# A change to a kernel

A Trainium2 kernel in raw Bass. Each change is traced through the code before it is run; then its result is given, and at the end why.

## The inputs

From the reference program:

~~~python
D_MODEL = 1024
BATCH = 1
SEQ = 512
DEPTH = 1
GRID_W = 64
CTX_LEN = 256
HEAD_DIM = 64
NA_WIDTH = D_MODEL // 2
NA_HEADS = NA_WIDTH // HEAD_DIM
NA_WIN_ROWS = 8
NA_WIN_COLS = 16
LRU_WIDTH = D_MODEL - NA_WIDTH
LRU_BLOCKS = 8
LRU_BLOCK = LRU_WIDTH // LRU_BLOCKS
CONV_W = 4
CONV_LEFT = (CONV_W - 1) // 2
LRU_C = 8.0
MIX_WIDTH = NA_WIDTH + LRU_WIDTH
IN_COLS = 3 * NA_WIDTH + 2 * LRU_WIDTH
SPLITS = (NA_WIDTH, 2 * NA_WIDTH, 3 * NA_WIDTH, 3 * NA_WIDTH + LRU_WIDTH)
N_EXPERTS = 16
N_GROUPS = 4
EXPERTS_PER_GROUP = N_EXPERTS // N_GROUPS
TOP_K = 2
EXPERT_FF = D_MODEL // 2
N_MOD = 6
ATTN_SCALE = HEAD_DIM ** -0.5
EPS = 1e-6
NEG_INF = -1e30
kernel_name = "hybrid_natten_rglru_groupmoe_dit"
~~~

The reference program's inputs, by name, type and shape:

~~~text
x: float32 [1, 512, 1024]
c: float32 [1, 1024]
ctx: float32 [1, 256, 1024]
c_ctx: float32 [1024]
w_mod: float32 [1, 1024, 6144]
b_mod: float32 [1, 6144]
norm_mix: float32 [1, 1024]
norm_ffn: float32 [1, 1024]
w_in: float32 [1, 1024, 2560]
w_out: float32 [1, 1024, 1024]
q_gain: float32 [1, 64]
k_gain: float32 [1, 64]
na_bias: float32 [1, 8, 15, 31]
conv_w: float32 [1, 4, 512]
conv_b: float32 [1, 512]
lru_w_r: float32 [1, 2, 8, 64, 64]
lru_b_r: float32 [1, 2, 512]
lru_w_i: float32 [1, 2, 8, 64, 64]
lru_b_i: float32 [1, 2, 512]
lru_lambda: float32 [1, 2, 512]
router_w: float32 [1024, 16]
router_b: float32 [16]
exp_w1: float32 [1, 16, 1024, 512]
exp_w3: float32 [1, 16, 1024, 512]
exp_w2: float32 [1, 16, 512, 1024]
~~~

## The kernel

This version passes the check below. Parts that the changes do not touch are left out, as marked.

~~~python
import concourse.bass as bass
from concourse import mybir
from contextlib import ExitStack
F32 = mybir.dt.float32
F32R = mybir.dt.float32r
I32 = mybir.dt.int32
U32 = mybir.dt.uint32
ALU = mybir.AluOpType
ACT = mybir.ActivationFunctionType
AX = mybir.AxisListType
P = 128
D = 1024
KD = D // P
T = 512
C = 256
NT = T // P
# ... lines 17 to 19 left out
HD = 64
H = 8
# ... lines 22 to 25 left out
MW = W // P
NE = 16
NG = 4
EG = NE // NG
# ... lines 30 to 39 left out
R = 32
CB = P // R
QD = D // CB
MAXT = 60
ORDER = [EG * (i % NG) + i // NG for i in range(NE)]
# ... lines 45 to 48 left out
C_BMOD, C_NMIX, C_NFFN, C_CW, C_CB, C_BR, C_BI, C_LAM, C_C, C_CC, C_QG, C_KG, NCOL = (
    0, 48, 56, 64, 80, 84, 92, 100, 108, 116, 124, 125, 126)
def build(nc, x, c, ctx_in, c_ctx, w_mod, b_mod, norm_mix, norm_ffn, w_in, w_out, q_gain, k_gain, na_bias,
# ... lines 52 to 59 left out
    with ctx:
        def sb(name, shape, dt=F32):
            return ctx.enter_context(nc.sbuf_tensor(name, shape, dt))
        def sem(name):
            return ctx.enter_context(nc.semaphore(name))
# ... lines 65 to 68 left out
        pre, pre_at = placed("pre", 22560, [P, 22560])
# ... lines 70 to 73 left out
        acct = sb("acct", [P, 512])
        ident = sb("ident", [P, P])
        ones = sb("ones", [P, P])
# ... lines 77 to 79 left out
        a1 = sb("a1", [P, KD, 2])
        ab2 = sb("ab2", [P, 2, KD])
        lam = sb("lam", [P, 6, 8])
        half_b = sb("half_b", [P, 16])
        small = sb("small", [P, 64])
        rsum = sb("rsum", [P, 3, 32])
        mx = sb("mx", [P, 3, 4])
        rw = sb("rw", [P, KD, NE])
        rb = sb("rb", [P, NE])
        epsc = sb("epsc", [P, 1])
        pts = [acct[:, :], pre[:, 21504:21504 + 512]]
        xs = pre[:, 0:6144].rearrange("p (j d) -> p j d", j=NT + NC)
        bm = pre[:, 0:6144].rearrange("p (v h k) -> p v h k", v=3, h=H)
        qT = pre[:, 6144:8192].rearrange("p (m t) -> p m t", m=MW)
        kT = pre[:, 8192:11264].rearrange("p (m t) -> p m t", m=MW)
        V = pre[:, 11264:15872].rearrange("p (j d) -> p j d", j=9)
        bias_raw = pre[:, 11264:11264 + H * BROW].rearrange("p (h k) -> p h k", h=H)
        gate_w = pre[:, 13568:15616].rearrange("p (g n) -> p g n", g=16)
        uc = pre[:, 15872:15872 + MW * 772].rearrange("p (m t) -> p m t", m=MW)
        LT0 = 15872 + MW * 772
        l_t, l_i, l_q, l_a = (pre[:, LT0 + 772 * n:LT0 + 772 * n + UO] for n in range(4))
        l_h = pre[:, LT0 + 772 * 4:LT0 + 772 * 4 + T]
        rows = pre[0:NCOL, LT0:LT0 + P]
        hxT = hx[:, :].rearrange("p (k t) -> p k t", k=KD)
        x2 = hx[:, 0:4096].rearrange("p (j d) -> p j d", j=NT)
# ... lines 105 to 109 left out
        mod_row = pre[:, 6144:8192]
        row_sum = small[:, 32:34]
        ffn_row = small[:, 36:60].rearrange("p (z k) -> p z k", z=3)
        hsum = sb("hsum", [P, 2, 2, H])
        ytmp = pre[:, 15872:15872 + 512]
        sq_out = pre[:, 20480:20480 + D]
        xn = pre[:, 0:4096].rearrange("p (b d) -> p b d", b=NT)
        h2T = pre[:, 13312:15360].rearrange("p (b k t) -> p b k t", b=2, k=KD)
        rt = pre[:, 12288:14336]
        xg = [pre[:, 20480:20736], hx[:, 4608:4864], hx[:, 5504:5760], hx[:, 5760:6016]]
        xm = pre[:, 20736:20992]
        hsT = pre[:, 20992:21248]
        esil = pre[:, 21248:21376]
        eact = pre[:, 21376:21504]
# ... lines 124 to 129 stand in the diff
        tile_n, row_n = sb("tile_n", [P, 2, NT]), sb("row_n", [P, 2, NT])
        cnt_id = sb("cnt_id", [P, P], I32)[:]
        sel_m = rt[:, 256:256 + NT * NE]
        before = rt[:, 1200:1200 + (NT + 1) * NE]
        oh_row = h2T[:, 1, 0:2, :].rearrange("p k t -> p (k t)").rearrange("p (n r) -> p n r", r=R)
        oh_tile = pre[:, 14592:14592 + 8 * MAXT].rearrange("p (b n) -> p b n", b=8)
        oh_val = pre[:, 15424:15424 + 16 * MAXT].rearrange("p (b n) -> p b n", b=8)
# ... lines 137 to 150 left out
        B = [ctx.enter_context(nc.psum_tensor(f"bank{i}", [P, 512], F32)) for i in range(8)]
        names = """pool_step slots_turned vz tr_ev2 xn_out1 rows_in ident_s consts_ready cols_ps cols_ready cs_ready
            ssq_ready srt_ready xn_ready tr_ps tr_ev mod_ps mod_ev rows2_ps hx_ready lam_ready u_ps
            u_ev conv_done g_ps g_ev macc red_ps red_ev gbc_ps gbc_ev gate_ps gate_a gate_i gate_t
            gate_q lru_free lru_done kq_ps kq_sq kq_ss kq_rt kq_ev kq_t kq_done v_ps v_ev vodd_in
            tab_z tab_in raw_in bm_ready sc_ps sc_max prob_ready prob_done pt_ps pt_ev o_ps ot_ev
            xr_in y_ps x2_ready sq2 rt2 xn2_ready h2_ps h2_ev lg_ps aff_ready dch ach pch gw_z gw_in
# ... lines 158 to 164 stand in the diff
         gate_ps, gate_a, gate_i, gate_t, gate_q, lru_free, lru_done, kq_ps, kq_sq, kq_ss, kq_rt, kq_ev,
         kq_t, kq_done, v_ps, v_ev, vodd_in, tab_z, tab_in, raw_in, bm_ready, sc_ps, sc_max, prob_ready,
         prob_done, pt_ps, pt_ev, o_ps, ot_ev, xr_in, y_ps, x2_ready, sq2, rt2, xn2_ready, h2_ps, h2_ev,
# ... lines 168 to 174 stand in the diff
        psem = [sem(f"mod_piece{i}") for i in range(2)]
        wsem = [sem(f"chunk_in{i}") for i in range(NSLOT)]
        csem = [sem(f"expert_chunk{i}") for i in range(11)]
        def cols(w, n0, n=512):
            return w[:, n0:n0 + n].rearrange("(k p) n -> p k n", p=P)
# ... lines 180 to 186 stand in the diff
        param_rows = [(r0, n, src.rearrange("(a b) -> a b", b=P)) for r0, n, src in (
            (C_BMOD, 48, b_mod[0]), (C_NMIX, 8, norm_mix[0]), (C_NFFN, 8, norm_ffn[0]), (C_CB, 4, conv_b[0]),
            (C_C, 8, c[0]), (C_CC, 8, c_ctx))]
        param_rows += [(r0, n, src.rearrange("k (a b) -> (k a) b", b=P)) for r0, n, src in (
# ... lines 191 to 201 left out
        def chunk(name):
            s_, val = place[name]
            return ring[:, s_, :].rearrange("p (k n) -> p k n", k=KD), wsem[s_], val
        PW = 256
        NP = 4 * D // PW
        def piece(i):
            return ring[:, 3, 2048 * (i % 2):2048 * (i % 2 + 1)].rearrange("p (k n) -> p k n", k=KD)
        homes = [pre[:, 4 * CH:5 * CH], ring[:, 1, :], ring[:, 3, :], pre[:, CH:2 * CH],
                 pre[:, 2 * CH:3 * CH], ring[:, 0, :], ring[:, 2, :], mixf, pre[:, 0:CH], hx[:, 0:CH],
                 pre[:, 3 * CH:4 * CH]]
        NH = len(homes)
        landed_at, landed_sum = [], [0] * NH
        for n in range(3 * NE):
            landed_sum[n % NH] += 16 if n % 3 == 2 else 32
            landed_at.append(landed_sum[n % NH])
        def chunk13(e, part):
            return homes[(3 * e + part) % NH].rearrange("p (w k n) -> p k w n", k=4, w=2)
        def chunk2(e):
            return homes[(3 * e + 2) % NH].rearrange("p (k n) -> p k n", k=4)
        H_, Y_ = B[2], B[5]
        def halves(*parts):
            n = parts[0].shape[1] // 2
            return [[part[:, n * z:n * (z + 1), :] for part in parts] for z in range(2)]
        v_gate = [gate_w[:, g, :] for g in range(16)]
        y_mm = []
        for j in range(NT):
            y_mm += [(j, hf, k) for hf in range(2) for k in range(MW, KD)]
            y_mm += [(j, hf, k) for k in range(MW) for hf in range(2)]
        NPAIR, NA = NT * MW, NT * H
        SB = ((0, 1), (3, 4))
        y_share = (3, 3, 4, 2, 2, 2) + (4,) * 10 + (6,)
        y_at = [sum(y_share[:i + 1]) for i in range(NPAIR + 1)]
        block = ctx.enter_context(nc.Block())
        @block.sync
        def _(sp):
            for r0, n, src in param_rows[5:]:
                sp.dma_start(pre[r0:r0 + n, LT0:LT0 + P], src).then_inc(rows_in, 16)
# ... lines 239 to 249 left out
            for i, (name, src, s_, free) in enumerate(stream):
# ... lines 251 to 256 left out
                sp.dma_start(ring[:, s_, :].rearrange("p (k n) -> p k n", k=KD), src).then_inc(wsem[s_], 16)
            pieces(12, NP)
            def fetch(n):
                e, part = n // 3, n % 3
# ... lines 261 to 268 stand in the diff
            sp.wait_ge(lru_done, MW)
            fetch(0)
            sp.wait_ge(v_ps, NT + NC)
            fetch(1)
            sp.wait_ge(macc, NP)
            fetch(2)
            sp.wait_ge(sc_max, 2 * NPAIR)
            sp.wait_ge(sc_ps, 2 * NPAIR)
            fetch(3)
            fetch(4)
            sp.wait_ge(y_ps, 2 * NT)
            for n in range(5, 8):
# ... lines 281 to 288 stand in the diff
            fetch(10)
            sp.wait_ge(plan_in, 1)
            for n in range(NH, 3 * NE):
                e, part = (n - NH) // 3, (n - NH) % 3
                if part == 0 or n == NH:
                    after = sp.value_load(plan[0:1, NE + ORDER[e + 1]:NE + ORDER[e + 1] + 1], min_val=2, max_val=MAXT)
                sp.wait_ge((half_ps, h_ps, yt_ps)[part], after)
                fetch(n)
# ... lines 297 to 300 left out
            for j in range(NT):
                sp.dma_start(out_cols[QC * j:QC * (j + 1)],
                             acc_dram[T * j:T * (j + 1), :].rearrange("(c r q) n -> c r (q n)", r=GR, q=CB)).then_inc(
# ... lines 304 to 306 left out
        def _(pool):
            g = nc.gpsimd
            link_n = [0]
            def link(ins):
                link_n[0] += 1
                ins.then_inc(pch, 1)
                pool.wait_ge(pch, link_n[0])
            link(g.memset(ident[:], 0.0))
            g.affine_select(out=ident[:], in_=ident[:], compare_op=ALU.not_equal, fill=1.0, base=0,
                            pattern=[[-1, P]], channel_multiplier=1).then_inc(ident_s, 1)
            g.memset(ones[:], 1.0).then_inc(consts_ready, 1)
# ... lines 318 to 327 left out
            g.memset(pre[:, 13568:15616], 0.0).then_inc(gw_z, 1)
# ... lines 329 to 333 left out
            for d in range(2):
                for gi, w in enumerate((lru_w_r, lru_w_i)):
                    for q in range(2):
                        g.dma_start(pre[HD * q:HD * (q + 1), 13568:15616].rearrange(
                            "p (d g m n) -> p d g m n", d=2, g=2, m=MW)[:, d, gi, :, HD * q:HD * (q + 1)],
# ... lines 339 to 343 left out
            g.dma_start(l_i[0:H, 0:TR * TC], na_bias[0].rearrange("h a b -> h (a b)")).then_inc(tab_z, 16)
            pool.wait_ge(tab_z, 16)
            link(g.tensor_copy(l_q[0:H, 0:TR * TC], l_i[0:H, 0:TR * TC][:, ::-1]))
# ... lines 347 to 354 stand in the diff
            for h in range(H):
                g.dma_start(bias_raw[:, h, :], bass.AP(tensor=table.tensor, offset=PAD - QC + TR * TC * h,
                                                       ap=[[1, QC], [TC, GR], [1, BROW]])).then_inc(raw_in, 16)
            pool.wait_ge(raw_in, 16 * H)
            pool.wait_ge(tr_ps, 2 * KD)
            for v, q0 in enumerate((0, QC, GW - QC)):
                k0 = (KCOL0[0], KCOL0[1], KCOL0[3])[v]
                off = QC + k0 - q0
                def view(h, j0, j1):
                    a = bias_raw[:, h, BROW - 1 - off - j0:BROW - off - j0]
                    return bass.AP(tensor=a.tensor, offset=a.offset, ap=[list(a.ap[0]), [-TC, GR], [-1, j1 - j0]])
                for h in range(H):
# ... lines 367 to 374 left out
                    elif v == 1:
# ... lines 376 to 389 left out
            g.dma_start(V[0:HD, 6:9, :], V[HD:P, 0:3, :]).then_inc(vodd_in, 16)
            g.dma_start(V[HD:P, 6:9, :], V[0:HD, 1:4, :]).then_inc(vodd_in, 16)
# ... lines 392 to 395 left out
            for j in range(NT):
                pool.wait_ge(xn2_ready, j + 1)
                g.dma_start(xn_dram[T * j:T * (j + 1), :].rearrange("(p q) n -> p (q n)", q=CB),
                            xn[:, j, :]).then_inc((xn_out, xn_out1)[j % 2], 16)
            g.dma_start(xn_dram[TRASH:TRASH + 4 * P, :].rearrange("(p q) n -> p (q n)", q=CB), xn[:, 0, :]).then_inc(
                xn_out, 16)
            pool.wait_ge(x2_ready, 2 * NT)
            for j in range(NT):
                g.dma_start(acc_dram[T * j:T * (j + 1), :].rearrange("(p q) n -> p (q n)", q=CB),
                            x2[:, j, :]).then_inc(acc_in, 16)
            g.dma_start(acc_dram[TRASH:TRASH + 4 * P, :].rearrange("(p q) n -> p (q n)", q=CB), x2[:, 0, :]).then_inc(
# ... lines 407 to 409 left out
            pool.wait_ge(lane_set, CB)
            g.tensor_tensor(pad_row, pad_row, lane4[:].to_broadcast([P, 64]), ALU.subtract).then_inc(pad_ready, 1)
# ... lines 412 to 456 left out
        def _(act):
            a = nc.scalar
            for r0, n, src in param_rows[:5]:
                act.dma_start(pre[r0:r0 + n, LT0:LT0 + P], src).then_inc(rows_in, 16)
            for r0, src in ((C_QG, q_gain), (C_KG, k_gain)):
                for q in range(2):
                    act.dma_start(pre[r0:r0 + 1, LT0 + HD * q:LT0 + HD * (q + 1)], src).then_inc(rows_in, 16)
# ... lines 464 to 467 left out
            a.activation(lam[:, 1, :], lam[:, 0, :], ACT.Exp, scale=-1.0).then_inc(lam_ready, 1)
            for j in range(NT + NC):
                act.wait_ge(xsem[j], 16)
                a.activation(hx[:, D * j:D * (j + 1)], xs[:, j, :], ACT.Square, accum_out=small[:, j:j + 1]).then_inc(ssq_ready, 1)
            act.wait_ge(ssq_ready, NT + NC)
            act.wait_ge(consts_ready, 3)
            a.activation(small[:, 8:8 + NT + NC], small[:, 0:NT + NC], ACT.Sqrt, scale=1.0 / D,
                         bias=epsc[:]).then_inc(srt_ready, 1)
            def mod_rows(n):
                act.wait_ge(mod_ps, n + 1)
                a.activation(mod_row[:, 512 * n:512 * (n + 1)], B[6][:, :], ACT.Copy).then_inc(mod_ev, 1)
            mod_rows(0)
            for k in range(KD):
                act.wait_ge(tr_ps, 2 * k + 2)
                a.activation(hxT[:, k, T:T + C], B[(2 * k + 1) % 6][:, 0:C], ACT.Copy).then_inc(tr_ev, 1)
            def context_rows(half):
                act.wait_ge(scale_ready, half + 1)
                for k in range(4 * half, 4 * half + 4):
                    a.activation(hxT[:, k, T:T + C], hxT[:, k, T:T + C], ACT.Identity, scale=a1[:, k, 1:2],
                                 bias=mod1[:, 8 * half + k % 4, 1:2]).then_inc(hc_ready, 1)
            mod_rows(1)
            act.wait_ge(tr_ev, KD)
# ... lines 490 to 493 left out
            for m in range(MW):
# ... lines 495 to 499 left out
                a.activation(uraw[:, m % 2, 1 + C + 3:1 + C + 3 + T].rearrange("p (r c) -> p c r", c=GW),
                             B[2 * (m % 3)][:, :].rearrange("p (c r) -> p c r", r=GR), ACT.Copy).then_inc(u_ev, 1)
                a.activation(uraw[:, m % 2, 1:1 + C], B[2 * (m % 3) + 1][:, 0:C], ACT.Copy).then_inc(u_ev, 1)
# ... lines 503 to 505 left out
            def gate(n):
# ... lines 507 to 514 left out
                a.activation(l_t[:, XO:XO + T], B[0][:, :], ACT.Tanh, scale=0.5,
                             bias=half_b[:, cr:cr + 1]).then_inc(ach, 1)
                a.activation(l_t[:, 0:C], B[2][:, 0:C], ACT.Tanh, scale=0.5, bias=half_b[:, cr:cr + 1]).then_inc(ach, 1)
                if n:
                    act.wait_ge(lru_free, n)
                a.activation(l_i[:, XO:XO + T], B[1][:, :], ACT.Tanh, scale=0.5,
                             bias=half_b[:, 8 + cr:9 + cr]).then_inc(ach, 1)
                a.activation(l_i[:, 0:C], B[2][:, C:2 * C], ACT.Tanh, scale=0.5,
                             bias=half_b[:, 8 + cr:9 + cr]).then_inc(gate_i, 1)
                act.wait_ge(ach, 3 * (n + 1))
                for lo, hi in ((0, C), (XO, XO + T)):
                    a.activation(l_a[:, lo:hi], l_t[:, lo:hi], ACT.Exp, scale=lam[:, 2, cr:cr + 1],
                                 bias=lam[:, 2, cr:cr + 1]).then_inc(gate_a, 1)
                act.wait_ge(gate_a, 2 * (n + 1))
                for lo, hi in ((0, C), (XO, XO + T)):
                    a.activation(l_t[:, lo:hi], l_t[:, lo:hi], ACT.Tanh, scale=lam[:, 4, cr:cr + 1],
                                 bias=lam[:, 4, cr:cr + 1]).then_inc(gate_t, 1)
# ... lines 532 to 542 left out
            def kq_root(i):
# ... lines 544 to 546 left out
                a.activation(hsum[:, i % 2, 1, :], hsum[:, i % 2, 0, :], ACT.Sqrt, scale=1.0 / HD,
                             bias=epsc[:]).then_inc(kq_rt, 1)
            for i in range(NKQ + NT + NC):
# ... lines 550 to 561 left out
                a.activation(V[:, j, :], B[VB[j]][:, :], ACT.Copy).then_inc(v_ev, 1)
            def probs(p, z):
# ... lines 564 to 566 left out
                a.activation(prob[:, b, 0:256], prob[:, b, 0:256], ACT.Exp,
                             bias=mx[:, 2, b:b + 1], accum_out=rsum[:, 0, i:i + 1]).then_inc(prob_ready, 1)
                a.activation(prob[:, b, 256:512], B[bank][:, 256:512], ACT.Exp, bias=mx[:, 2, b:b + 1],
                             accum_out=rsum[:, 1, i:i + 1]).then_inc(prob_ready, 1)
            def pt_copy(p, z):
                act.wait_ge(pt_ps, 2 * p + z + 1)
                if p:
                    act.wait_ge(o_ps, p)
                a.activation(pts[z], B[5][:, :], ACT.Copy).then_inc(pt_ev, 1)
            def square2(j):
                act.wait_ge(x2_ready, 2 * (j + 1))
                if j:
                    act.wait_ge(sq2, j)
                a.activation(sq_out, x2[:, j, :], ACT.Square, accum_out=small[:, 20 + j:21 + j]).then_inc(sq2, 1)
            def root2(j0, j1):
                act.wait_ge(sq2, j1)
                a.activation(small[:, 24 + j0:24 + j1], small[:, 20 + j0:20 + j1], ACT.Sqrt, scale=1.0 / D,
                             bias=epsc[:]).then_inc(rt2, 1)
            for i in range(NPAIR + 1):
                for z in range(2):
                    if i >= 1:
# ... lines 588 to 613 stand in the diff
                a.activation(esil, H_[:, 0:P], ACT.Silu).then_inc(sil_ready, 1)
            def gather_index(h, i):
                act.wait_ge(xg_in[i], 16 * h)
                act.wait_ge(rows_taken, 4 * h + i - 3)
                a.activation(cur_g[i][:], slot_tok[:, bass.ds(4 * h + i, 1)], ACT.Copy).then_inc(cur_g_ready, 1)
            def scatter_index(h, i):
                if not isinstance(h, int) or h:
                    act.wait_ge(y_in[i], 16 * h)
                a.activation(cur_s[i][:], slot_tok[:, bass.ds(4 * h + i, 1)], ACT.Copy).then_inc(cur_s_ready, 1)
# ... lines 623 to 626 left out
            def activation(gt):
                if not isinstance(gt, int) or gt:
                    act.wait_ge(act_ready, gt)
                gate_half(gt)
# ... lines 631 to 652 left out
        def _(dve):
            v = nc.vector
            link_n = [0]
            def link(ins):
                link_n[0] += 1
                ins.then_inc(dch, 1)
                dve.wait_ge(dch, link_n[0])
            for q in range(CB):
                v.memset(lane4[R * q:R * (q + 1), :], float(q - CB)).then_inc(lane_set, 1)
# ... lines 662 to 666 left out
            v.tensor_reduce(row_sum, ident[:].rearrange("p (q r) -> p r q", q=4)[:, 0:2, :], AX.X,
                            ALU.add).then_inc(row_sum_ready, 1)
# ... lines 669 to 692 left out
            for j in range(NT + NC):
                v.tensor_scalar(xs[:, j, :], xs[:, j, :], small[:, 8 + j:9 + j], None, ALU.mult).then_inc(xn_ready, 1)
# ... lines 695 to 697 left out
            dve.wait_ge(tr_ev2, KD)
            for half in range(2):
                dve.wait_ge(rows2_ps, half + 1)
                part, aa = mod1[:, 8 * half:8 * half + 8, :], a1[:, 4 * half:4 * half + 4, :]
                bias = col[:, C_BMOD:C_BMOD + 16].rearrange("p (z h k) -> p h z k", z=2, h=2)[:, half]
# ... lines 703 to 707 left out
                v.tensor_tensor(aa, aa, gain, ALU.mult).then_inc(scale_ready, 1)
                dve.wait_ge(scale_ready, half + 1)
# ... lines 710 to 712 left out
            def mod_piece(n):
                src = piece(n)
# ... lines 715 to 721 left out
                else:
                    dst = acct[:, PW * (n % 2):PW * (n % 2 + 1)]
                    if n > 4 and n % 2 == 0:
                        dve.wait_ge(red_ps, n // 2 - 2)
                for k in range(KD):
                    if k == 0 and quarter in (1, 2):
                        ins = v.tensor_scalar(dst, src[:, k, :], cs[:, k, 0:1], None, ALU.mult)
                    else:
                        ins = v.scalar_tensor_tensor(out=dst, in0=src[:, k, :], scalar=cs[:, k, 0:1], in1=dst,
                                                     op0=ALU.mult, op1=ALU.add)
                    if k < KD - 1:
# ... lines 733 to 746 left out
                        link(ins)
                    else:
                        ins.then_inc(conv_done, 1)
            def reduced(n):
# ... lines 751 to 759 stand in the diff
                v.tensor_scalar(dst[:, :, P * j:P * (j + 1)], B[5 + i % 2][:, :].rearrange("p (m t) -> p m t", m=MW),
                                gain, None, ALU.mult).then_inc(kq_done, 1)
            def kq_sums(i):
                dve.wait_ge(kq_sq, i + 1)
                v.tensor_reduce(hsum[:, i % 2, 0, :], qsq[:, i % 2, :].rearrange("p (h d) -> p h d", h=H), AX.X,
                                ALU.add).then_inc(kq_ss, 1)
            def kq_norm(i):
                b = i % 2
                dve.wait_ge(kq_rt, i + 1)
                link(v.reciprocal(hsum[:, b, 1, :], hsum[:, b, 1, :]))
                if i >= 2:
                    dve.wait_ge(kq_t, i - 1)
                v.tensor_tensor(knat[:, b, :].rearrange("p (h d) -> p h d", h=H),
                                B[3 + b][:, :].rearrange("p (h d) -> p h d", h=H),
                                hsum[:, b, 1, :].unsqueeze(2).to_broadcast([P, H, HD]), ALU.mult).then_inc(kq_ev, 1)
            steps = {"p": mod_piece, "c": conv, "r": reduced, "s": kq_sums, "n": kq_norm}
            for what in "c0 p0 p1 c1 p2 p3 c2 p4 p5 c3 r0 s0 p6 n0 p7 s1 n1 p8 r1 p9".split():
# ... lines 777 to 830 left out
                v.tensor_copy(dst[:, 512 * (i % 2):512 * (i % 2 + 1)], B[GB[i]][:, :]).then_inc(gbc_ev, 1)
            broadcast_row(0)
            broadcast_row(1)
# ... lines 834 to 839 stand in the diff
                bank = SB[p % 2][z]
                var = (0, 1, 1, 2)[t]
                if p == 0:
# ... lines 843 to 847 left out
                link(v.tensor_reduce(mx[:, 0, b:b + 1], prob[:, b, 0:256], AX.X, ALU.max))
                link(v.tensor_reduce(mx[:, 1, b:b + 1], B[bank][:, 256:512], AX.X, ALU.max))
                v.tensor_scalar(mx[:, 2, b:b + 1], mx[:, 0, b:b + 1], mx[:, 1, b:b + 1], -1.0, ALU.max,
                                ALU.mult).then_inc(sc_max, 1)
            def prob_norm(p):
# ... lines 853 to 855 left out
                link(v.reciprocal(rsum[:, 2, sl], rsum[:, 2, sl]))
                for z in range(2):
                    b = 2 * (p % 2) + z
                    v.tensor_scalar(prob[:, b, :], prob[:, b, :], rsum[:, 2, 2 * p + z:2 * p + z + 1], None,
                                    ALU.mult).then_inc(prob_done, 1)
            def out_rows(p):
                t, m = p // MW, p % MW
                dve.wait_ge(o_ps, p + 1)
                v.tensor_copy(mix[:, m, P * t:P * (t + 1)], B[6][:, P * m:P * (m + 1)]).then_inc(ot_ev, 1)
            def residual(n):
# ... lines 866 to 869 left out
                else:
                    dve.wait_ge(x2_ready, n)
                dve.wait_ge(y_ps, n + 1)
                link(v.tensor_tensor(ytmp, B[YB[hf]][:, :], gax[:, 512 * hf:512 * (hf + 1)], ALU.mult))
# ... lines 874 to 892 stand in the diff
                if i >= 2:
                    out_rows(i - 2)
                if i < NPAIR:
# ... lines 896 to 899 left out
                if i == NPAIR - 1:
                    roots_in(1, 0, 2)
                    normalise(0)
# ... lines 903 to 917 stand in the diff
                return rt[:, 64 * n:64 * n + NT * w].rearrange("p (j e) -> p j e", j=NT)
            def bc(a2, w):
                return a2.to_broadcast([P, NT, w])
# ... lines 921 to 923 left out
            m1 = rt[:, 960:960 + NT].unsqueeze(2)
            m2 = rt[:, 968:968 + NT].unsqueeze(2)
            upto, ntile, basev, halves_n = (counts[:, n, :] for n in range(4))
            wk = [rt[:, 1100 + 8 * n:1100 + 8 * n + 2 * NT].rearrange("p (k j) -> p k j", k=2) for n in range(4)]
# ... lines 928 to 934 left out
            def first_max(src, rev, dst, w):
                link(v.tensor_reduce(m1, src, AX.X, ALU.max))
                link(v.tensor_tensor(dst, src, bc(m1, w), ALU.is_equal))
                link(v.tensor_tensor(dst, dst, rev, ALU.mult))
# ... lines 939 to 945 stand in the diff
            link(v.tensor_tensor(hv, s4[:, :, 0:2], s4[:, :, 2:4], ALU.max))
            link(v.tensor_tensor(lv, s4[:, :, 0:2], s4[:, :, 2:4], ALU.min))
            g1, g2 = (h2v[:, :, n] for n in range(2))
# ... lines 949 to 956 left out
            gmb = gmask.rearrange("p j g -> p (j g)").unsqueeze(2).to_broadcast([P, NT * NG, EG])
# ... lines 958 to 973 left out
            oh_both = rt[:, 2 * NTE:4 * NTE].rearrange("p (k j e) -> p k j e", k=2, j=NT)
            picked = rt[:, 5 * NTE:7 * NTE].rearrange("p (k j e) -> p k j e", k=2, j=NT)
            def both(a, w):
                return a.unsqueeze(1).to_broadcast([P, 2, NT, w])
            link(v.tensor_tensor(picked, oh_both, both(aff, NE), ALU.mult))
            link(v.tensor_reduce(wk[0], picked, AX.X, ALU.add))
            link(v.tensor_tensor(wk[2][:, 0, :], wk[0][:, 0, :], wk[0][:, 1, :], ALU.add))
            link(v.reciprocal(wk[2][:, 0, :], wk[2][:, 0, :]))
# ... lines 982 to 1003 left out
            def match(dst, numbers, n0, n1, w):
                return v.tensor_tensor(dst[:, n0:n1, :], cnt_row[:, 0:w].unsqueeze(1).to_broadcast([P, n1 - n0, w]),
                                       numbers[:, n0:n1].unsqueeze(2).to_broadcast([P, n1 - n0, w]), ALU.is_equal)
            link(match(oh_tile, tile_f, 0, 2 * NT, MAXT))
            v.tensor_tensor(oh_val[:, :, 0:MAXT].rearrange("p (k j) n -> p k j n", k=2),
                            oh_tile.rearrange("p (k j) n -> p k j n", k=2),
                            both(tok_f[:].unsqueeze(2).to_broadcast([P, NT, MAXT]), MAXT),
                            ALU.mult).then_inc(oh_ready, 1)
            v.tensor_tensor(oh_val[:, :, MAXT:2 * MAXT], oh_tile,
                            gatew[:].rearrange("p k j -> p (k j)").unsqueeze(2).to_broadcast([P, 2 * NT, MAXT]),
# ... lines 1014 to 1029 left out
            link(v.scalar_tensor_tensor(out=idx_f, in0=found, scalar=float(CB), in1=idx_f, op0=ALU.mult, op1=ALU.add))
# ... lines 1031 to 1034 left out
            def wide(z):
                return ab2[:, z, :].unsqueeze(2).to_broadcast([P, KD, R])
            def blocks(ap):
                return ap.rearrange("p (b t) -> p b t", b=KD)
            def take_rows(h, i):
                n = 4 * h + i
# ... lines 1041 to 1047 stand in the diff
                if not isinstance(n, int) or n:
                    dve.wait_ge(h_ps, n)
                dve.wait_ge(xm_scaled, n + 1)
                v.tensor_tensor(blocks(hsT), blocks(xm), wide(1), ALU.add).then_inc(hs_ready, 1)
            def gated(n):
# ... lines 1053 to 1055 left out
                v.tensor_tensor(eact, esil, H_[:, P:2 * P], ALU.mult).then_inc(act_ready, 1)
                if not isinstance(n, int) or n:
                    dve.wait_ge(yt_ps, n)
                dve.wait_ge(act_ready, n + 1)
# ... lines 1060 to 1101 left out
        def _(pe):
            te = nc.tensor
# ... lines 1104 to 1106 left out
            te.transpose(B[7][:, 0:NCOL], rows, ident[0:NCOL, 0:NCOL]).then_inc(cols_ps, 1)
# ... lines 1108 to 1132 left out
            pe.wait_ge(row_sum_ready, 1)
            def turn_rows_of_mod(half):
                for n in range(8 * half, 8 * half + 8):
                    if n % 4 == 0:
                        pe.wait_ge(mod_ev, n // 4 + 1)
                    ins = te.matmul(B[7][:, 2 * n:2 * n + 2], mod_row[:, P * n:P * (n + 1)], row_sum, start=True,
                                    stop=True)
                ins.then_inc(rows2_ps, 1)
            def project_u(slot, m, half):
                for lo, n, rows_done in ((0, T, hx_ready), (T, C, hc_ready)):
                    bank = 2 * (m % 3) + (lo > 0)
                    for k in range(4 * half, 4 * half + 4):
                        pe.wait_ge(rows_done, k + 1)
                        ins = te.matmul(B[bank][:, 0:n], slot[:, k, P * m:P * (m + 1)], hxT[:, k, lo:lo + n],
                                        start=(k == 0), stop=(k == KD - 1))
                    if half:
                        ins.then_inc(u_ps, 1)
            def project_g(slot, m):
                for k in range(KD):
                    ins = te.matmul(B[4 + m % 2][:, :], slot[:, k, P * m:P * (m + 1)], hxT[:, k, 0:T], start=(k == 0),
                                    stop=(k == KD - 1))
# ... lines 1154 to 1166 left out
            pe.wait_ge(u_ev, 2)
            project_u(slot, 3, 0)
            project_u(slot, 3, 1)
            def reduce_mod(n):
# ... lines 1171 to 1180 stand in the diff
            slot, s, val = chunk("g")
            pe.wait_ge(s, val)
            for m in range(MW):
                if m == 0:
# ... lines 1185 to 1188 left out
            def gates(n):
# ... lines 1190 to 1197 left out
                te.matmul(B[0][:, :], wr, uc[:, m, XO:XO + T], start=True, stop=True)
                te.matmul(B[1][:, :], wi_, uc[:, m, XO:XO + T], start=True, stop=True)
                te.matmul(B[2][:, 0:C], wr, uc[:, m, 0:C], start=True, stop=True)
                te.matmul(B[2][:, C:2 * C], wi_, uc[:, m, 0:C], start=True, stop=True).then_inc(gate_ps, 1)
            def kq_turn(i):
# ... lines 1203 to 1205 left out
                for m in range(MW):
                    ins = te.transpose(B[5 + i % 2][:, P * m:P * (m + 1)], knat[:, i % 2, P * m:P * (m + 1)], ident[:])
                ins.then_inc(kq_t, 1)
            def tokens(slot, j, bank, done):
                for k in range(KD):
                    ins = te.matmul(B[bank][:, :], hxT[:, k, P * j:P * (j + 1)], slot[:, k, :], start=(k == 0),
                                    stop=(k == KD - 1))
                ins.then_inc(done, 1)
            def broadcast_row(i):
                src = (gax, gfx)[i // 2]
                te.matmul(B[GB[i]][:, :], ones[:], src[:, 512 * (i % 2):512 * (i % 2 + 1)], start=True,
# ... lines 1217 to 1268 left out
            def turn_probs(p, z):
                b = 2 * (p % 2) + z
                pe.wait_ge(prob_done, 2 * p + z + 1)
                if p or z:
                    pe.wait_ge(pt_ev, 2 * p + z)
                for q in range(4):
                    ins = te.transpose(B[5][:, P * q:P * (q + 1)], prob[:, b, P * q:P * (q + 1)], ident[:])
                ins.then_inc(pt_ps, 1)
            def values(p):
                t, m = p // MW, p % MW
                pe.wait_ge(pt_ev, 2 * p + 2)
                if p == MW:
                    pe.wait_ge(vodd_in, 32)
                if p:
                    pe.wait_ge(ot_ev, p)
                chunks = ((0, 1), (6, 7), (7, 8), (2, 3))[t] + (4, 5)
                for q in range(4):
                    for z in range(2):
                        ins = te.matmul(B[6][HD * z:HD * (z + 1), P * m:P * (m + 1)],
                                        V[:, chunks[q], HD * (2 * m + z):HD * (2 * m + z + 1)],
                                        pts[z][:, P * q:P * (q + 1)], start=(q == 0), stop=(q == 3))
                ins.then_inc(o_ps, 1)
            out_at = [chunk(f"o{hf}") for hf in range(2)]
            def project_out(n):
                j, hf, k = y_mm[n]
                if n == 0:
                    pe.wait_ge(lru_done, MW)
                    pe.wait_ge(red_ev, 4)
                if j == 0 and k == MW:
                    pe.wait_ge(*out_at[hf][1:])
                if k == MW and j:
                    pe.wait_ge(x2_ready, 2 * (j - 1) + hf + 1)
                if k < MW and hf == 0:
                    pe.wait_ge(ot_ev, MW * j + k + 1)
                ins = te.matmul(B[YB[hf]][:, :], mix[:, k, P * j:P * (j + 1)], out_at[hf][0][:, k, :], start=(k == MW),
# ... lines 1304 to 1309 stand in the diff
                    scores(i)
                for z in range(2):
                    if i >= 1:
                        turn_probs(i - 1, z)
                    for n in (ys[:len(ys) // 2], ys[len(ys) // 2:])[z]:
# ... lines 1315 to 1350 stand in the diff
            for q in range(CB):
                ins = te.matmul(B[7][R * q:R * (q + 1), 0:QD], ones[:, 0:R], gfx[:, QD * q:QD * (q + 1)], start=True,
                                stop=True)
            ins.then_inc(gf_ps, 1)
            pe.wait_ge(rank_m, 1)
            te.matmul(B[1][:, 0:NT * NE], tri[:], sel_m, start=True, stop=False)
            te.matmul(B[1][:, 0:NT * NE], ones[:], before[:, 0:NT * NE], start=False, stop=True)
            te.matmul(B[1][:, NT * NE:(NT + 1) * NE], ones[:], before[:, NT * NE:(NT + 1) * NE], start=True,
                      stop=True).then_inc(rank_ps, 1)
            pe.wait_ge(oh_ready, 3)
            for n in range(2 * NT):
                for q in range(CB):
                    ins = te.matmul(B[6][R * q:R * (q + 1), 0:2 * MAXT], oh_row[:, n, :], oh_val[:, n, :],
                                    start=(n == 0), stop=(n == 2 * NT - 1))
            ins.then_inc(oh_used, 1)
            def products(n, e, first):
                pe.wait_ge(hs_ready, n + 1)
                if not isinstance(n, int) or n:
                    pe.wait_ge(act_ready, n)
                for k in range(KD):
                    if first and k % 4 == 0:
                        pe.wait_ge(csem[(3 * e + k // 4) % NH], landed_at[3 * e + k // 4])
                    w = chunk13(e, k // 4)
                    for q in range(CB):
                        ins = te.matmul(H_[R * q:R * (q + 1), 0:2 * P].rearrange("p (w n) -> p w n", w=2),
                                        hsT[:, R * k:R * (k + 1)], w[:, k % 4, :, P * q:P * (q + 1)], start=(k == 0),
                                        stop=(k == KD - 1))
                    if k == KD // 2 - 1:
                        ins.then_inc(half_ps, 1)
                ins.then_inc(h_ps, 1)
            def rows_out(n1, e):
                pe.wait_ge(t2_ev, n1)
                pe.wait_ge(y_ev, n1)
                pe.wait_ge(csem[(3 * e + 2) % NH], landed_at[3 * e + 2])
# ... lines 1385 to 1422 left out
~~~

## The check

Each version is built for the chip and then run in the instruction-level simulator with its race detector on. The run must end, and the outputs must be finite and agree with the reference within bounds. A version can fail by a data race, a semaphore race, a deadlock, NaN or inf, wrong values, a read of memory that it has not written, or a refusal by the build. The simulator fills memory that was never written with NaN and refuses most reads of bytes that still belong to an earlier tile. The race detector takes semaphore waits and drains, with what follows from them, as order. Queue order serves between TensorE's matmuls and transposes, except in the row-tile case below; on another engine it does not order a compute instruction's write after an earlier compute instruction's read, whatever the distance. It also counts as data races, when nothing orders them, two engines on one PSUM bank and 32-partition quadrant, reads included; two matmuls from different row tiles of one tiling mode into one bank and quadrant; and two Pool instructions in which different Q7 cores both read or both write the same 16 partitions, the cores being counted from each operand's start partition. A wait on an engine's compute instruction covers its earlier compute instructions. Most reads of SBUF or PSUM bytes last written under another tensor's name are refused, padding included.

## Change 1, to the kernel above

~~~diff
--- before.py
+++ after.py
@@ -124,6 +124,8 @@
         eT = pre[:, 21504:21632]
         ysb = [pre[:, 21632:21888], pre[:, 21888:22144], hx[:, 4864:5120], hx[:, 5120:5376]]
         gfx4 = pre[:, 22144:22400]
+        rws = pre[:, 22400:22528].rearrange("p (k e) -> p k e", k=KD)
+        shift_sum = pre[:, 22528:22528 + NE]
         tri = sb("tri", [P, P])
         tok_id = sb("tok_id", [P, NT], I32)
         tok_f = sb("tok_f", [P, NT])
@@ -158,7 +160,7 @@
             rank_m oh_ready oh_used rank_ps plan_in xn_out tok_ready sil_ready t2_ev fin_out misc_in
             rw_in h_ps hs_ready yt_ps y_ev cur_g_ready cur_s_ready acc_in gf_ps gf_ev lane_set
             sil_warm pad_ready bank_z row_sum_ready scale_ready hc_ready h2_ev2 rows_taken xm_scaled
-            act_ready ffn_in half_ps""".split()
+            act_ready ffn_in half_ps rws_ready logit_in roots_set""".split()
         (pool_step, slots_turned, vz, tr_ev2, xn_out1, rows_in, ident_s, consts_ready, cols_ps,
          cols_ready, cs_ready, ssq_ready, srt_ready, xn_ready, tr_ps, tr_ev, mod_ps, mod_ev, rows2_ps,
          hx_ready, lam_ready, u_ps, u_ev, conv_done, g_ps, g_ev, macc, red_ps, red_ev, gbc_ps, gbc_ev,
@@ -168,7 +170,8 @@
          lg_ps, aff_ready, dch, ach, pch, gw_z, gw_in, rank_m, oh_ready, oh_used, rank_ps, plan_in,
          xn_out, tok_ready, sil_ready, t2_ev, fin_out, misc_in, rw_in, h_ps, hs_ready, yt_ps, y_ev,
          cur_g_ready, cur_s_ready, acc_in, gf_ps, gf_ev, lane_set, sil_warm, pad_ready, bank_z,
-         row_sum_ready, scale_ready, hc_ready, h2_ev2, rows_taken, xm_scaled, act_ready, ffn_in, half_ps) = [sem(n) for n in names]
+         row_sum_ready, scale_ready, hc_ready, h2_ev2, rows_taken, xm_scaled, act_ready, ffn_in,
+         half_ps, rws_ready, logit_in, roots_set) = [sem(n) for n in names]
         xg_in = [sem(f"rows_in{par}") for par in range(4)]
         y_in = [sem(f"sums_in{par}") for par in range(4)]
         xsem = [sem(f"x_in{j}") for j in range(NT + NC)]
@@ -180,7 +183,8 @@
         wm, wi, wo = w_mod[0], w_in[0], w_out[0]
         GB = (0, 1)
         YB = (2, 7)
-        RB = (3, 5)
+        XB = ((0, 1), (3, 4), (0, 1), (3, 4))
+        LB = (5, 5, 5, 6)
         VB = (3, 0, 4, 3, 4, 3)
         NKQ = 2 * NT + NC
         G0 = 3
@@ -261,8 +265,8 @@
                 if part < 2:
                     for w, src in enumerate((exp_w1, exp_w3)):
                         sp.dma_start(chunk13(e, part)[:, :, w, :],
-                                     src[0, ORDER[e]].rearrange("(p k) n -> p k n", p=P)[
-                                         :, 4 * part:4 * part + 4, :]).then_inc(csem[n % NH], 16)
+                                     src[0, ORDER[e], 512 * part:512 * (part + 1), :].rearrange(
+                                         "(p k) n -> p k n", p=P)).then_inc(csem[n % NH], 16)
                 else:
                     sp.dma_start(chunk2(e), exp_w2[0, ORDER[e]].rearrange("(p k) n -> p k n", p=P)).then_inc(
                         csem[n % NH], 16)
@@ -281,8 +285,8 @@
                 fetch(n)
             sp.wait_ge(xn_out, 8 * NT + 16)
             sp.wait_ge(xn_out1, 8 * NT)
+            fetch(8)
             sp.wait_ge(h2_ps, 2 * NT)
-            fetch(8)
             sp.wait_ge(acc_in, 16 * NT + 16)
             fetch(9)
             sp.wait_ge(slots_turned, 1)
@@ -347,8 +351,10 @@
             g.dma_start(tz[:, PAD:PAD + H * TR * TC].rearrange("a (h k) -> (a h) k", h=H),
                         l_q[0:H, 0:TR * TC]).then_inc(tab_in, 16)
             for z, src in enumerate((b_mod[0, 4 * D:5 * D], b_mod[0, 3 * D:4 * D], norm_ffn[0])):
-                g.dma_start(ffn_row[:, z, :], src.rearrange("(p k) -> p k", p=P)).then_inc(ffn_in, 16)
-            g.dma_start(rw[:], router_w.rearrange("(p k) e -> p k e", p=P)).then_inc(rw_in, 16)
+                g.dma_start(ffn_row[:, z, :].rearrange("p (h k) -> p h k", h=2),
+                            src.rearrange("(h p k) -> p h k", h=2, p=P)).then_inc(ffn_in, 16)
+            g.dma_start(rw[:].rearrange("p (h k) e -> p h k e", h=2),
+                        router_w.rearrange("(h p k) e -> p h k e", h=2, p=P)).then_inc(rw_in, 16)
             g.dma_start(rb[:],
                         bass.AP(tensor=router_b.tensor, offset=0, ap=[[0, P], [1, NE]])).then_inc(rw_in, 16)
             pool.wait_ge(tab_in, 48)
@@ -588,26 +594,34 @@
                         pt_copy(i - 1, z)
                     if i < NPAIR:
                         probs(i, z)
-                if i in (8, 12, 16):
+                if i in (8, 12):
                     square2((i - 8) // 4)
                 if i == 13:
                     root2(0, 2)
-            def router_rows(j):
-                act.wait_ge(h2_ps, 2 * j + 1)
+            def router_rows(j, h, done):
+                act.wait_ge(h2_ps, 2 * j + h + 1)
                 if j >= 2:
                     act.wait_ge(lg_ps, j - 1)
-                for k in range(MW):
-                    a.activation(h2T[:, j % 2, k, :], B[RB[j % 2]][:, P * k:P * (k + 1)],
-                                 ACT.Identity, scale=ab2[:, 0, k:k + 1], bias=ab2[:, 1, k:k + 1]).then_inc(h2_ev, 1)
+                a.activation(h2T[:, j % 2, 4 * h:4 * h + 4, :].rearrange("p k t -> p (k t)"), B[XB[j][h]][:, :],
+                             ACT.Copy).then_inc(done, 1)
+            square2(2)
             root2(2, 3)
-            router_rows(0)
-            router_rows(1)
+            act.wait_ge(o_ps, NPAIR)
+            router_rows(0, 0, h2_ev)
+            router_rows(1, 0, h2_ev)
+            act.wait_ge(h2_ev2, 2)
+            router_rows(2, 0, h2_ev)
+            router_rows(2, 1, h2_ev2)
+            router_rows(3, 0, h2_ev)
             square2(3)
             root2(3, 4)
-            router_rows(2)
-            router_rows(3)
-            act.wait_ge(lg_ps, NT)
-            a.activation(rt[:, 0:NT * NE], B[0][:, 0:NT * NE], ACT.Sigmoid).then_inc(aff_ready, 1)
+            act.wait_ge(logit_in, NT + 1)
+            a.activation(rt[:, 0:NT * NE], rt[:, 256:256 + NT * NE], ACT.Sigmoid).then_inc(aff_ready, 1)
+            for j in (2, 3):
+                act.wait_ge(roots_set, j)
+                a.activation(xn[:, j, :].rearrange("p (q h m) -> p h q m", q=CB, h=2),
+                             x2[:, j, :].rearrange("p (h q m) -> p h q m", q=CB, h=2), ACT.Copy,
+                             scale=small[:, 24 + j:25 + j]).then_inc(xn2_ready, 1)
             a.activation(esil[:, 0:1], epsc[:], ACT.Silu).then_inc(sil_warm, 1)
             def gate_half(n):
                 act.wait_ge(h_ps, n + 1)
@@ -751,9 +765,8 @@
                 dve.wait_ge(red_ps, n + 1)
                 if n == 0:
                     dve.wait_ge(ffn_in, 48)
-                m0, z = HD * (n % 2), 1 - n // 2
-                v.tensor_tensor(ab2[m0:m0 + HD, z, :], B[7][m0:m0 + HD, 0:KD], ffn_row[m0:m0 + HD, z, :],
-                                ALU.add).then_inc(red_ev, 1)
+                k0, z = 4 * (n % 2), 1 - n // 2
+                v.tensor_tensor(ab2[:, z, k0:k0 + 4], B[7][:, 0:4], ffn_row[:, z, k0:k0 + 4], ALU.add).then_inc(red_ev, 1)
             def kq_evac(i):
                 dve.wait_ge(kq_t, i + 1)
                 j, dst, gain = (i, kT, col[:, C_KG:C_KG + 1]) if i < NT + NC else (i - NT - NC, qT, small[:, 30:31])
@@ -834,6 +847,11 @@
             dve.wait_ge(red_ev, 4)
             link(v.tensor_scalar(ab2[:, 0, :], ab2[:, 0, :], 1.0, None, ALU.add))
             link(v.tensor_tensor(ab2[:, 0, :], ab2[:, 0, :], ffn_row[:, 2, :], ALU.mult))
+            dve.wait_ge(rw_in, 32)
+            link(v.tensor_tensor(rws, rw[:], ab2[:, 1, :].unsqueeze(2).to_broadcast([P, KD, NE]), ALU.mult))
+            link(v.tensor_reduce(shift_sum, rws.rearrange("p k e -> p e k"), AX.X, ALU.add))
+            v.tensor_tensor(rws, rw[:], ab2[:, 0, :].unsqueeze(2).to_broadcast([P, KD, NE]), ALU.mult).then_inc(
+                rws_ready, 1)
             def score(p, z):
                 t, m = p // MW, p % MW
                 b = 2 * (p % 2) + z
@@ -874,19 +892,22 @@
                 v.tensor_tensor(x2[:, j, 512 * hf:512 * (hf + 1)], x2[:, j, 512 * hf:512 * (hf + 1)],
                                 ytmp, ALU.add).then_inc(x2_ready, 1)
             def normalise(j):
-                v.tensor_scalar(xn[:, j, :], x2[:, j, :], small[:, 24 + j:25 + j], None,
+                v.tensor_scalar(xn[:, j, :].rearrange("p (q h m) -> p h q m", q=CB, h=2),
+                                x2[:, j, :].rearrange("p (h q m) -> p h q m", q=CB, h=2), small[:, 24 + j:25 + j], None,
                                 ALU.mult).then_inc(xn2_ready, 1)
             def router_rows(j):
                 dve.wait_ge(h2_ps, 2 * j + 2)
                 if j >= 2:
                     dve.wait_ge(lg_ps, j - 1)
-                for k in range(MW):
-                    v.tensor_scalar(h2T[:, j % 2, MW + k, :], B[RB[j % 2] + 1][:, P * k:P * (k + 1)],
-                                    ab2[:, 0, MW + k:MW + k + 1], ab2[:, 1, MW + k:MW + k + 1], ALU.mult,
-                                    ALU.add).then_inc(h2_ev2, 1)
+                v.tensor_copy(h2T[:, j % 2, MW:KD, :].rearrange("p k t -> p (k t)"), B[XB[j][1]][:, :]).then_inc(h2_ev2, 1)
             def roots_in(n, j0, j1):
                 dve.wait_ge(rt2, n)
-                link(v.reciprocal(small[:, 24 + j0:24 + j1], small[:, 24 + j0:24 + j1]))
+                v.reciprocal(small[:, 24 + j0:24 + j1], small[:, 24 + j0:24 + j1]).then_inc(roots_set, 1)
+                dve.wait_ge(roots_set, n)
+            def logit_rows(j):
+                v.scalar_tensor_tensor(out=rt[:, 256 + NE * j:256 + NE * (j + 1)], in0=B[LB[j]][:, NE * j:NE * (j + 1)],
+                                       scalar=small[:, 24 + j:25 + j], in1=a1[:].rearrange("p k s -> p (k s)"),
+                                       op0=ALU.mult, op1=ALU.add).then_inc(logit_in, 1)
             for i in range(NPAIR + 2):
                 if 1 <= i <= NPAIR:
                     prob_norm(i - 1)
@@ -903,15 +924,19 @@
                 if i == NPAIR:
                     normalise(1)
             router_rows(0)
+            router_rows(1)
             residual(2 * NT - 2)
             residual(2 * NT - 1)
+            router_rows(3)
             roots_in(2, 2, 3)
-            normalise(2)
-            router_rows(1)
+            dve.wait_ge(lg_ps, NT - 1)
+            v.tensor_copy(a1[:].rearrange("p k s -> p (k s)"), B[5][:, NT * NE:(NT + 1) * NE]).then_inc(logit_in, 1)
+            dve.wait_ge(logit_in, 1)
+            for j in range(NT - 1):
+                logit_rows(j)
             roots_in(3, 3, 4)
-            normalise(3)
-            router_rows(2)
-            router_rows(3)
+            dve.wait_ge(lg_ps, NT)
+            logit_rows(NT - 1)
             NTE = NT * NE
             aff = rt[:, 0:NTE].rearrange("p (j e) -> p j e", j=NT)
             def rv(n, w=NE):
@@ -939,7 +964,6 @@
                 link(v.tensor_reduce(m2, dst, AX.X, ALU.max))
                 link(v.tensor_tensor(dst, rev, bc(m2, w), ALU.is_equal))
             dve.wait_ge(aff_ready, 1)
-            dve.wait_ge(rw_in, 32)
             link(v.tensor_tensor(sel, aff, rb[:].unsqueeze(1).to_broadcast([P, NT, NE]), ALU.add))
             s4 = sel.rearrange("p j (g e) -> p (j g) e", e=EG)
             hv, lv, h2v = (z.rearrange("p j (g e) -> p (j g) e", e=2) for z in (hi, lo, hi2))
@@ -1041,7 +1065,7 @@
                 dve.wait_ge(xg_in[i], 16 * h + 16)
                 if not isinstance(n, int) or n:
                     dve.wait_ge(hs_ready, n)
-                v.transpose(blocks(xm), xg[i].rearrange("p (t b) -> p b t", b=KD)).then_inc(rows_taken, 1)
+                v.transpose(xm.rearrange("p (h k t) -> p h k t", h=2, k=4), xg[i].rearrange("p (h t k) -> p h k t", h=2, k=4)).then_inc(rows_taken, 1)
                 dve.wait_ge(rows_taken, n + 1)
                 v.tensor_tensor(blocks(xm), blocks(xm), wide(0), ALU.mult).then_inc(xm_scaled, 1)
             def shift_rows(n):
@@ -1171,10 +1195,9 @@
                 pe.wait_ge(macc, 6 + 2 * n)
                 if n:
                     pe.wait_ge(red_ev, n)
-                for k in range(KD):
-                    ins = te.matmul(B[7][HD * (n % 2):HD * (n % 2 + 1), k:k + 1],
-                                    acct[:, :].rearrange("p (m k) -> p m k", k=KD)[:, :, k], ones[:, 0:1], start=True,
-                                    stop=True)
+                for k in range(4):
+                    ins = te.matmul(B[7][:, k:k + 1], acct[:, :].rearrange("p (m k) -> p m k", k=4)[:, :, k], ones[:, 0:1],
+                                    start=True, stop=True)
                 ins.then_inc(red_ps, 1)
             pe.wait_ge(cols_ready, 1)
             pe.wait_ge(consts_ready, 3)
@@ -1304,6 +1327,16 @@
                                 stop=(k == MW - 1))
                 if k == MW - 1:
                     ins.then_inc(y_ps, 1)
+            def router(j, h):
+                if j == 1 and h == 0:
+                    pe.wait_ge(prob_done, NA)
+                if j >= 2:
+                    pe.wait_ge(h2_ev if h == 0 else h2_ev2, j - 1)
+                pe.wait_ge(x2_ready, 2 * j + h + 1)
+                for k in range(4):
+                    ins = te.transpose(B[XB[j][h]][:, P * k:P * (k + 1)],
+                                       x2[:, j, :].rearrange("p (h m k) -> p h m k", h=2, k=4)[:, h, :, k], ident[:])
+                ins.then_inc(h2_ps, 1)
             for i in range(NPAIR + 1):
                 ys = range(y_at[i - 1] if i else 0, y_at[i])
                 if i < NPAIR:
@@ -1315,36 +1348,28 @@
                         project_out(n)
                 if i >= 1:
                     values(i - 1)
-            def router(j):
-                if j == 1:
-                    pe.wait_ge(pt_ev, NA)
-                    pe.wait_ge(ot_ev, NPAIR)
-                elif j >= 2:
-                    pe.wait_ge(h2_ev, MW * (j - 1))
-                    pe.wait_ge(h2_ev2, MW * (j - 1))
-                pe.wait_ge(xn2_ready, j + 1)
+                if i == NPAIR - 1:
+                    router(0, 0)
+                    router(0, 1)
+            def logits(j):
                 for k in range(KD):
-                    ins = te.transpose(B[RB[j % 2] + k // 4][:, P * (k % 4):P * (k % 4 + 1)],
-                                       xn[:, j, :].rearrange("p (m k) -> p m k", k=KD)[:, :, k], ident[:])
-                    if k % 4 == 3:
-                        ins.then_inc(h2_ps, 1)
-            def logits(j):
-                if j == 0:
-                    pe.wait_ge(rw_in, 32)
-                for k in range(KD):
-                    pe.wait_ge(h2_ev if k < MW else h2_ev2, MW * j + k % MW + 1)
-                    ins = te.matmul(B[0][:, NE * j:NE * (j + 1)], h2T[:, j % 2, k, :], rw[:, k, :],
+                    pe.wait_ge(h2_ev if k < MW else h2_ev2, j + 1)
+                    ins = te.matmul(B[LB[j]][:, NE * j:NE * (j + 1)], h2T[:, j % 2, k, :], rws[:, k, :],
                                     start=(k == 0), stop=(k == KD - 1))
                 ins.then_inc(lg_ps, 1)
-            router(0)
+            router(1, 0)
+            router(1, 1)
             for n in range(y_at[NPAIR], len(y_mm)):
                 project_out(n)
-            router(1)
+            te.matmul(B[5][:, NT * NE:(NT + 1) * NE], ones[:], shift_sum, start=True, stop=True)
             logits(0)
-            router(2)
+            router(2, 0)
+            router(2, 1)
             logits(1)
-            router(3)
+            router(3, 0)
             logits(2)
+            router(3, 1)
+            pe.wait_ge(ot_ev, NPAIR)
             logits(3)
             pe.wait_ge(macc, NP)
             pe.wait_ge(x2_ready, 2 * NT)
~~~

### Trace

1. The hunks in order.
- New views `rws` (pre 22400:22528) and `shift_sum` (22528:22544).
- New semaphores `rws_ready`, `logit_in`, `roots_set`.
- `RB` is replaced by `XB` (banks 0,1 / 3,4) and `LB` (banks 5,5,5,6).
- `fetch` of w1/w3 uses feature 512*part + 4p + k instead of 8p + k.
- `fetch(8)` moves ahead of the `h2_ps` wait.
- `ffn_row` and `rw` load with the same (h p k) order.
- ACT: `router_rows(j, h, done)` copies whole banks, the sigmoid reads rt 256:320, and xn rows 2 and 3 are normalised there.
- DVE: `reduced` writes 4 columns of `ab2`; `rws` and `shift_sum` are built; `normalise` permutes xn; `router_rows`, `roots_in` and `logit_rows` change; the later `rw_in` wait goes; `take_rows` transposes with new views.
- PE: `reduce_mod` uses 4 columns, `router(j, h)` transposes x2, `logits` uses `rws`, and one matmul broadcasts the shift.

2. Do `h2_ps`, `h2_ev` and `h2_ev2` count correctly? `router` increments `h2_ps` 8 times, in the order (0,0) to (3,1). ACT increments `h2_ev` 4 times. `h2_ev2` comes from DVE for j=0 and 1, ACT for j=2, DVE for j=3. ACT starts j=2 after `act.wait_ge(h2_ev2, 2)`. DVE's j=3 waits `h2_ps` 8, and `router(3, 1)` is issued after `logits(2)`, which waits `h2_ev2` 3. Hence the third increment can only be ACT's and the fourth DVE's. The two writers are ordered.

3. Is there a cycle at the tail? PE at i=15 issues `router(0, 0)`, needing `x2_ready` 1; the prefix sums of `y_share` give 16 matmuls by i=5, so row 0 is long projected. `router(1, *)` waits `prob_done` 32 and `x2_ready` 4. `project_out` 62 and 63 then need `ot_ev` 16, which DVE gives in `out_rows(15)` at i=17. DVE next takes `router_rows(0)` and `(1)`, whose transposes precede those projections, then residuals 6 and 7. `router(2, *)` waits only for j=0's copies; `logits(2)` for ACT's j=2 copies, which need `lg_ps` 1. DVE's j=3 needs `lg_ps` 2 and `h2_ps` 8. Each awaited event lies earlier in its producer's stream, so no cycle appears.

4. Bank reuse. Banks 0,1 hold scores(14) before `router(0, *)`; at i=15 `turn_probs(14, 1)` waits `prob_done` 30, set by DVE after the score reads; the head of `prob_norm` is left out, but it multiplies ACT's exponentials and must follow them. Banks 3,4 are guarded by `prob_done` 32. `router(2, *)` and `router(3, *)` wait for the copies of j-2 (`h2_ev`, `h2_ev2` at 1 and 2). Bank 5 was read last by `pt_copy(15, 1)`, and `values(15)` waits `pt_ev` 32 before the shift matmul. DVE reads bank 5 after `lg_ps` 3, when the only further logits go to bank 6, itself guarded by `ot_ev` 16. Consecutive groups in bank 5 use disjoint columns and each finishes before the next starts; the Trainium skill's PSUM page says a start clears bits, not data. No bank conflict results.

5. Nothing waits on `rws_ready`. Does PE read `rws` or `shift_sum` unordered? DVE writes both before the score loop, and PE later waits `prob_done` 32 and `x2_ready`, increments of later DVE instructions. Those waits cover the earlier writes.

6. SBUF overlaps. `h2T` (13312:15360) lies over V (11264:15872). DVE's `router_rows(0)` writes 13824:14336, the V chunk j=5 that `values(15)` reads; `out_rows(15)` waited `o_ps` 16 first. ACT has `act.wait_ge(o_ps, NPAIR)`. rt 256:320 is pre 12544:12608, written after `lg_ps` 3, which follows `values(15)` in PE order. It is clear of `h2T`. `rws` overlaps `l_h` (22048:22560); the LRU lines are left out, so that overlap cannot be checked to its end.

7. `fetch(8)` fills pre[0:CH], where xn lies. PE no longer reads xn; its last readers are the DMAs counted in `xn_out` 48 and `xn_out1` 32, both awaited. ACT's x2 reads for rows 2 and 3 precede those DMAs, so `fetch(9)` over hx follows them. Closed.

8. `xn2_ready` has two writers: DVE 1 and 2, ACT 3 and 4. ACT waits `roots_set` 2, a DVE increment later than `normalise(1)`, so the order is fixed. `logit_in` reaches 1 + 4 = 5, matching `NT + 1`.

9. Router arithmetic: x2 transposed gives feature 512h + 4m + k in slot 4h+k; `ab2`, `ffn_row` and `rw` use that order. The logit is root * sum(x2 * ab2_0 * rw) + sum(ab2_1 * rw), as before algebraically. `reduce_mod` reads acct column 4m+k into partition m, also consistent.

10. Now the expert path under the same order. xn is stored as (q h m), so a gathered partition 32q + r holds at column 128h + m the feature 512h + 128q + m. `chunk13` wants partition p, slot 4h+k to be feature 512h + 4p + k. With p = 32q + t that is column 128h + 4t + k. The 32x32 transpose of block (h, k) therefore needs input columns 4t + k for t = 0..31, a view ordered h, k, t. The removed line had that form: `"p (t b) -> p b t"`.

11. The new line reads `xg[i].rearrange("p (h t k) -> p h t k", h=2, k=4)`. That does not move k ahead of t; it is the contiguous row, shape [128, 2, 32, 4], against an output [128, 2, 4, 32]. Streamed in order, block (0, 0) takes columns 0..31, not 0, 4, ..., 124. Take q=0, h=0, k=0, t=1: partition 1 receives feature 1, while w1 row 4 and `ab2[1, 0, 0]`, also feature 4, are applied to it. At k=1, t=0 it receives feature 32 where feature 1 belongs. Does a later line undo this? `xm_scaled`, `shift_rows` and `products` all index slot R*k with `ab2` and weights in the 4p + k order, so nothing restores it. Nearly every feature meets another's weight.

12. Could the unequal shapes be refused at build? Both hold 256 elements per partition with equal partitions; the Trainium skill gives only the 32x32 block rule, and no printed line shows a shape check. A refusal is the second possibility.

13. Weighing: synchronisation, banks and counts hold on the printed lines. The transpose view in `take_rows` is wrong on every schedule and feeds all experts with permuted features, finite throughout. The forecast is wrong values, with refusal of the mismatched shapes as the alternative.

Verdict before the run: it gives wrong values (chance of passing: 8 in 100).

### Result

The version passed the check. It also gave the right result on a Trainium2 chip.

## Why change 1 passed

A near version failed with a data race:

~~~text
RaceCondition: Single-core race (core 0)
READ(pre) without proper synchronization with prior op WRITE(pre) which is Activation instruction #256, but this READ is only synchronized with Activation instructions through #255.
Prior Instruction I-1349 : ACT Activation wait:S[h2_ps]>=1 out=[dt.float32@pre_set+13312:[[22560, 128], [1, 512]]] in=[dt.float32@bank0_set:[[512, 128], [1, 512]], 0, 1, 0] func=ActivationFunctionType.Copy  update:S[h2_ev]++1
[cut]
~~~

From that version to this one:

~~~diff
--- before.py
+++ after.py
@@ -605,7 +605,8 @@
                 a.activation(h2T[:, j % 2, 4 * h:4 * h + 4, :].rearrange("p k t -> p (k t)"), B[XB[j][h]][:, :],
                              ACT.Copy).then_inc(done, 1)
-            router_rows(0, 0, h2_ev)
             square2(2)
             root2(2, 3)
+            act.wait_ge(o_ps, NPAIR)
+            router_rows(0, 0, h2_ev)
             router_rows(1, 0, h2_ev)
             act.wait_ge(h2_ev2, 2)
~~~

The easiest break is the early transpose. `router(0, 0)` now issues at `i == NPAIR - 1`, before `values(15)`, so `h2_ps` 1 no longer says that V is finished. ACT's first copy writes pre 13312:13824, exactly V[:, 4, :] (11264 + 4 * 512), and every `values` call reads chunk 4 through `+ (4, 5)`. `act.wait_ge(o_ps, NPAIR)` holds the copy until `values(15)` has incremented `o_ps` to 16.

The near version ran `router_rows(0, 0, h2_ev)` straight after the loop, with only `h2_ps` before it. Its message names that write, I-1349, at pre+13312 with wait `h2_ps` >= 1. The line of the unsafe READ is cut, but `values(15)` on PE is the only printed read of V after `router(0, 0)`: its `pe.wait_ge(pt_ev, 2 * p + 2)` reaches the last `pt_copy`, likely Activation #255, and nothing orders the next one on ACT, the copy #256, against that read.

The deciding rule comes from the check and the message: a wait on an engine's compute instruction covers its earlier compute instructions, none later. In the old kernel `router(0)` stood after the whole loop, so its `h2_ps` increment covered `values(15)`.

The `take_rows` views also gave right values, in the check and on the chip. How `v.transpose` pairs the unequal shapes is not printed.

The trace in hindsight. Step 11 went wrong. It read `xg[i].rearrange("p (h t k) -> p h t k", h=2, k=4)` as a stream that fills each 32x32 block with contiguous columns. That was an assumption about how `v.transpose` walks a four-dimensional view, supported by no quoted rule, and the run contradicts its conclusion.

Step 10's requirement, columns 4t + k, agrees with the weight order 4p + k and the xn order (q h m). The print showed an output view of h, k, t set against an input view of h, t, k. That swap of the last two dimensions was a reason to treat the pairing as open; likely it yields the needed columns, but no printed line proves it. Step 10's closing claim, that the input view must be ordered h, k, t, rests on the same assumption and falls with it: the version passed with h, t, k. Step 12's possible refusal did not occur either, and step 13 called the fault certain on that unproved reading.

Step 3 says that `router(2, *)` waits only for j=0's copies. It also waits `x2_ready` 5 and 6, but `project_out` 48 and 52 have already awaited those counts on PE, so the step's conclusion stands.

Step 6 did close the race that the near version met, by the right line, but in one clause without noting that the ACT write falls on chunk 4.

To carry over. When a producer is moved earlier, check that the semaphore its consumer waits on still covers the last reader of any buffer the consumer overwrites. Do not call values wrong on an assumed walk order of a multi-dimensional transpose view.
